# Transformer layer: latent attention, recurrent RWKV heads, memory attention, output projection

A Trainium2 kernel in Tile, and a series of changes to it. Each change is traced through the code, then its result is given.

`phase_a` loads the input, scaled by `lng`, as a high and a low `F32R` part, `xh` and `xl`, and `mtile(i)` multiplies it by one 128-column weight tile of `order`, with three TensorE products per step in `mm3`. The results go to shift-mixed rows in `zm_d`, queries in `qx_d` and gates in `gate_d`. Before and between those tiles run sample attention over a page pool, the recurrent features and the recurrent segments, each in pools opened on the right side and dropped afterwards. `phase_m` attends to the memory, `phase_b` runs causal latent attention over the prompt, and `phase_c` projects the mixed heads kept in `mix_d`. Tile hands out the slots of each tag and sets the semaphores between engines and DMAs from the recorded accesses.

## The inputs

The reference program's inputs, by name, type and shape:

~~~text
x_prompt: float32 [1, 1024, 1024]
x_sample: float32 [8, 8, 1024]
mem_prompt: float32 [1, 256, 1024]
cache_ckv: float32 [1, 160, 128, 128]
cache_kpe: float32 [1, 160, 128, 32]
page_table: int32 [8, 16]
state_wkv: float32 [1, 8, 4, 64, 64]
state_shift: float32 [1, 8, 896]
cache_mem_k: float32 [1, 8, 256, 4, 64]
cache_mem_v: float32 [1, 8, 256, 4, 64]
ln_g: float32 [1, 1024]
w_in: float32 [1, 1024, 2592]
q_norm_g: float32 [1, 256]
kv_norm_g: float32 [1, 128]
w_uq: float32 [1, 256, 8, 96]
w_uk: float32 [1, 128, 8, 64]
w_uv: float32 [1, 128, 8, 64]
shift_mu: float32 [1, 896]
w0: float32 [1, 256]
w_up: float32 [1, 64, 256]
a0: float32 [1, 256]
a_up: float32 [1, 64, 256]
k_k: float32 [1, 256]
k_a: float32 [1, 256]
r_k: float32 [1, 4, 64]
lnx_g: float32 [1, 256]
lnx_b: float32 [1, 256]
mem_norm_g: float32 [1, 1024]
w_mem_kv: float32 [1, 1024, 2, 4, 64]
w_out: float32 [1, 1024, 1024]
final_g: float32 [1024]
~~~

## The kernel

This version passes the check below. Parts that the changes do not touch are left out, as marked.

~~~python
from contextlib import ExitStack
import numpy as np
import concourse.bass as bass
import concourse.tile as tile
from concourse import mybir
from concourse.bass import ds
F32 = mybir.dt.float32
F32R = mybir.dt.float32r
BF16 = mybir.dt.bfloat16
I32 = mybir.dt.int32
AF = mybir.ActivationFunctionType
ALU = mybir.AluOpType
AX = mybir.AxisListType
PSUM = bass.MemoryType.PSUM
P = 128
D = 1024
SEQ = 1024
NS = 64
NT = SEQ + NS
DB, DT = 8, 8
KT = D // P
N_MEM = 256
PAST = 2048
PAGES = 16
RMS_EPS = 1e-6
GN_EPS = 64e-5
MLA_SCALE = 96.0 ** -0.5
NEG = -1e30
CH = [(0, 368), (368, 728), (728, 1088)]
E05 = float(np.exp(-0.5))
O_CQ, O_CKV, O_KR, O_GM, O_Z, O_GR, O_QX, O_GX = 0, 256, 384, 416, 928, 1824, 2080, 2336
def consts():
# ... lines 33 to 37 left out
    pos = np.concatenate([np.arange(SEQ), PAST + np.tile(np.arange(DT), DB)]).astype(f)
# ... lines 39 to 96 left out
def layouts(a):
    A = {k: np.asarray(v) for k, v in a.items()}
# ... lines 99 to 103 left out
    def mt(c0, n):
        return w[:, c0:c0 + n * P].reshape(KT, P, n, P).transpose(2, 1, 0, 3)
    o["wz"], o["wgr"], o["wqx"] = mt(O_Z, 7), mt(O_GR, 2), mt(O_QX, 2)
    o["wg"] = np.concatenate([mt(O_GM, 4), mt(O_GX, 2)], 0)
    o["wnat"] = w[:, :O_GM].reshape(KT, P, O_GM).transpose(1, 0, 2)
    o["lng"] = A["ln_g"][0].reshape(KT, P).T
    o["mng"] = A["mem_norm_g"][0].reshape(KT, P).T
    o["mem"] = A["mem_prompt"][0]
    o["memT"] = A["mem_prompt"][0].T.reshape(KT, P, N_MEM)
    o["wmem"] = A["w_mem_kv"][0].reshape(KT, P, 512)
    o["qng"] = A["q_norm_g"][0].reshape(2, P).T
# ... lines 115 to 127 left out
    o["wa"] = np.concatenate([A["w_up"][0], A["a_up"][0]], 0)
    hv = lambda n: A[n].reshape(2, P).T
    o["hv"] = np.stack([hv(n) for n in ("w0", "a0", "k_k", "k_a", "r_k", "lnx_g", "lnx_b")], 1)
    o["sshT"] = A["state_shift"][0].reshape(DB, 7, P).transpose(2, 1, 0)
# ... lines 132 to 140 left out
    o["fg"] = np.broadcast_to(A["final_g"][None], (P, D))
    return {k: np.ascontiguousarray(v) for k, v in o.items()}
OUTS = [
    ("y_prompt", (1, SEQ, D)), ("y_sample", (DB, DT, D)),
# ... lines 145 to 150 left out
def mm3(nc, out, lh, ll, rh, rl, start, stop):
    nc.tensor.matmul(out, lhsT=lh, rhs=rh, start=start, stop=False)
    nc.tensor.matmul(out, lhsT=lh, rhs=rl, start=False, stop=False)
    nc.tensor.matmul(out, lhsT=ll, rhs=rh, start=False, stop=stop)
def build(tc, A, dbg=None, upto=99):
    nc = tc.nc
    g = K()
    with ExitStack() as ctx:
        per = ctx.enter_context(tc.tile_pool(name="per", bufs=1))
        g.ident = per.tile([P, P], F32, name="ident")
        g.gate_d = tc.dram_tile([8, P, NT], F32, name="gate_d")
        g.mix_d = tc.dram_tile([8, P, NT], F32, name="mix_d")
        g.qx_d = tc.dram_tile([2, P, NT], F32, name="qx_d")
        g.zm_d = tc.dram_tile([7, P, NT], F32, name="zm_d")
        g.lat_d = tc.dram_tile([4, P, SEQ], F32, name="lat_d")
        g.kr_d = tc.dram_tile([5, P, 2, 4, P], F32, name="kr_d")
        g.rw_d = tc.dram_tile([5, P, 6, 256], F32, name="rw_d")
        g.mix_s = per.tile([P, 4, NS], F32, name="mix_s")
        g.cqs = per.tile([P, 2, NS], F32, name="cqs")
        g.cks = per.tile([P, NS], F32, name="cks")
        g.ckn = per.tile([NS, P], F32, name="ckn")
        g.kps = per.tile([32, NS], F32, name="kps")
        g.dC = per.tile([P, 2, 24], F32, name="dC")
        g.nn = per.tile([P, 2, 17], F32, name="nn")
        rsb, rps = phase_a(tc, A, g)
        rps.release()
        rsb.release()
        mq, mps = phase_m(tc, A, g)
        phase_b(tc, A, g)
        mps.release()
        mq.release()
        phase_c(tc, A, g)
def phase_a(tc, A, g):
    nc = tc.nc
    ident = g.ident
    with ExitStack() as ctx:
        sp = ctx.enter_context(tc.tile_pool(name="p1", bufs=1))
        zp = sp
        pm = ctx.enter_context(tc.tile_pool(name="p1ps", bufs=1, space=PSUM))
        mm = lambda: pm.tile([P, 512], F32, name="mm", tag="mm", bufs=5)
        def right(name):
            q = tc.alloc_tile_pool(name=name, bufs=1, side="right")
            v = tc.alloc_tile_pool(name=name + "ps", bufs=1, side="right", space=PSUM)
            return q, v, lambda: v.tile([P, 512], F32, name="ax", tag="ax", bufs=3)
        def drop(q, v):
            v.release()
            q.release()
        np_, nps, pt = right("nat")
        lng = sp.tile([P, KT], F32, name="lng")
        nc.sync.dma_start(out=lng, in_=A["lng"])
        xh = sp.tile([P, KT, NT], F32R, name="xh")
        xl = sp.tile([P, KT, NT], F32R, name="xl")
        ss = sp.tile([P, 9], F32, name="ss")
        inv = sp.tile([P, 9], F32, name="inv")
        rep = sp.tile([P, NT], F32, name="rep")
        nc.vector.memset(ss, 1.0)
        wr = {}
        def wload(key, src):
            t = sp.tile([P, KT, P], F32, name="wr", tag="wr", bufs=2)
            nc.sync.dma_start(out=t, in_=src)
            wr[key] = t
        order = ([("z", j, "wz", j) for j in range(7)] + [("g", 6 + j, "wgr", j) for j in range(2)]
                 + [("qx", j, "wqx", j) for j in range(2)] + [("g", j, "wg", j) for j in (4, 5, 0, 1, 2, 3)])
        mpow = sp.tile([P, 1], F32, name="mpow")
        nc.vector.memset(mpow, -0.5)
        eps = sp.tile([P, 1], F32, name="eps")
        nc.vector.memset(eps, RMS_EPS)
        def rsqrt(out, ssum, n, cols):
            nc.gpsimd.tensor_scalar(out=out, in0=ssum, scalar1=1.0 / n, scalar2=RMS_EPS, op0=ALU.mult, op1=ALU.add)
            nc.gpsimd.tensor_tensor(out=out, in0=out, in1=mpow.broadcast_to([P, cols]), op=ALU.pow)
        TT = [(0, 2), (3, 5), (6, 8)]
        for ci, (a, b) in enumerate(CH):
            for k in range(KT):
                xs = np_.tile([P, 368], F32, name="xs", tag="xs", bufs=4)
                nc.sync.dma_start(out=xs[:, :b - a], in_=A["xT"][k, :, a:b])
                nc.scalar.activation(out=xh[:, k, a:b], in_=xs[:, :b - a], func=AF.Copy, scale=lng[:, k:k + 1])
                nc.vector.scalar_tensor_tensor(out=xl[:, k, a:b], in0=xs[:, :b - a], scalar=lng[:, k:k + 1],
                                               in1=xh[:, k, a:b].bitcast(F32), op0=ALU.mult, op1=ALU.subtract)
            if ci == 0:
                nc.sync.dma_start(out=ident, in_=A["ident"])
                nw = nat_weights(nc, A, np_)
            t0, t1 = TT[ci]
            for t in range(t0, t1 + 1):
                n = P if t < 8 else NS
                xn = np_.tile([P, D], F32, name="xn", tag="xn", bufs=1)
                nc.sync.dma_start(out=xn[:n], in_=A["xn"][t * P:t * P + n])
# ... lines 237 to 239 left out
            for t in range(t0, t1 + 1):
                bc = np_.tile([P, P], F32, name="bc", tag="bc", bufs=2)
                nc.gpsimd.tensor_copy(out=bc, in_=inv[:, t:t + 1].broadcast_to([P, P]))
                nc.tensor.transpose(ps[:, (t - t0) * P:(t - t0 + 1) * P], bc, ident)
            w = min(NT - t0 * P, (t1 + 1 - t0) * P)
            nc.scalar.copy(out=rep[:, t0 * P:t0 * P + w], in_=ps[:, :w])
        natural(tc, A, g, np_, mm, pt, xh, xl, inv, rsqrt, nw)
        drop(np_, nps)
        mu = sp.tile([P, 7], F32, name="mu")
        nc.sync.dma_start(out=mu, in_=A["mu"])
        omu = sp.tile([P, 7], F32, name="omu")
        nc.vector.tensor_scalar(out=omu, in0=mu, scalar1=-1.0, scalar2=1.0, op0=ALU.mult, op1=ALU.add)
        ssh = sp.tile([P, 7, 8], F32, name="ssh")
        nc.sync.dma_start(out=ssh, in_=A["sshT"])
        shc = sp.tile([P, 7, 9], F32, name="shc")
        def split_w(key, scale):
            raw = wr.pop(key)
            wh = sp.tile([P, KT, P], F32R, name="wh", tag="wh", bufs=2)
            wl = sp.tile([P, KT, P], F32R, name="wl", tag="wl", bufs=2)
            if scale == 1.0:
                nc.gpsimd.tensor_copy(out=wh, in_=raw)
                nc.vector.tensor_tensor(out=wl, in0=raw, in1=wh.bitcast(F32), op=ALU.subtract)
            else:
                nc.scalar.mul(out=wh, in_=raw, mul=scale)
                nc.vector.scalar_tensor_tensor(out=wl, in0=raw, scalar=scale, in1=wh.bitcast(F32),
                                               op0=ALU.mult, op1=ALU.subtract)
            return wh, wl
        def mtile(i):
            kind, j, src, sj = order[i]
            if i not in wr:
                wload(i, A[src][sj])
            if i + 1 < len(order):
                wload(i + 1, A[order[i + 1][2]][order[i + 1][3]])
            wh, wl = split_w(i, {"z": 1.0, "qx": 0.125}.get(kind, 0.5))
            if kind == "z":
                zt = zp.tile([P, 1 + SEQ + 72], F32, name="zt", tag="zt", bufs=2)
                zs = zt[:, 1 + SEQ:].rearrange("p (b n) -> p b n", n=9)
                nc.gpsimd.memset(zt[:, 0:1], 0.0)
                nc.gpsimd.tensor_copy(out=zs[:, :, 0], in_=ssh[:, j])
            for (a, b) in CH:
                ps = mm()
                for k in range(KT):
                    mm3(nc, ps[:, :b - a], wh[:, k], wl[:, k], xh[:, k, a:b], xl[:, k, a:b], k == 0, k == KT - 1)
                pb = min(b, SEQ)
                if kind == "z":
                    nc.vector.tensor_tensor(out=zt[:, 1 + a:1 + pb], in0=ps[:, :pb - a], in1=rep[:, a:pb], op=ALU.mult)
                    if b > SEQ:
                        nc.vector.tensor_tensor(
                            out=zs[:, :, 1:9], in0=ps[:, SEQ - a:b - a].rearrange("p (b n) -> p b n", n=8),
                            in1=rep[:, SEQ:NT].rearrange("p (b n) -> p b n", n=8), op=ALU.mult)
                elif kind == "qx":
                    g2 = zp.tile([P, 368], F32, name="g2", tag="g2", bufs=2)
                    nc.vector.tensor_tensor(out=g2[:, :b - a], in0=ps[:, :b - a], in1=rep[:, a:b], op=ALU.mult)
                    nc.sync.dma_start(out=g.qx_d[j, :, a:b], in_=g2[:, :b - a])
                else:
                    g2 = zp.tile([P, 368], F32, name="g2", tag="g2", bufs=2)
                    nc.vector.tensor_tensor(out=g2[:, :b - a], in0=ps[:, :b - a], in1=rep[:, a:b], op=ALU.mult)
                    th = zp.tile([P, 368], F32, name="th", tag="th", bufs=2)
                    nc.scalar.activation(out=th[:, :b - a], in_=g2[:, :b - a], func=AF.Tanh)
                    gs = zp.tile([P, 368], F32, name="gs", tag="gs", bufs=2)
                    dst = gs[:, :b - a]
                    nc.vector.scalar_tensor_tensor(out=dst, in0=th[:, :b - a], scalar=1.0, in1=g2[:, :b - a],
                                                   op0=ALU.add, op1=ALU.mult)
                    nc.sync.dma_start(out=g.gate_d[j, :, a:b], in_=dst)
            if kind == "z":
                nc.gpsimd.tensor_copy(out=shc[:, j, 0:1], in_=zt[:, SEQ:SEQ + 1])
                nc.gpsimd.tensor_copy(out=shc[:, j, 1:9], in_=zs[:, :, 8])
                zm = zp.tile([P, NT + 8], F32, name="zm", tag="zm", bufs=2)
                nc.scalar.activation(out=zm, in_=zt[:, 0:NT + 8], func=AF.Copy, scale=mu[:, j:j + 1])
                nc.vector.scalar_tensor_tensor(out=zm, in0=zt[:, 1:NT + 9], scalar=omu[:, j:j + 1], in1=zm,
                                               op0=ALU.mult, op1=ALU.add)
                nc.sync.dma_start(out=g.zm_d[j, :, 0:SEQ], in_=zm[:, 0:SEQ])
                nc.sync.dma_start(out=g.zm_d[j, :, SEQ:NT].rearrange("p (b n) -> p b n", n=8),
                                  in_=zm[:, SEQ:].rearrange("p (b n) -> p b n", n=9)[:, :, 1:9])
        q, v, bank = right("smp")
        mla_sample(tc, A, g, q, bank)
        for i in range(7):
            mtile(i)
        drop(q, v)
        q, v, bank = right("ew")
        sh = q.tile([9, 7 * P], F32, name="sh")
        for a, b in ((0, 4), (4, 7)):
# ... lines 322 to 330 left out
        for i in range(7, 10):
            mtile(i)
        drop(q, v)
        q, v, _ = right("rw")
        rwkv_setup(tc, A, g, q)
        for s in list(range(8)) + [None]:
            rwkv_seg(tc, A, g, q, v, s)
        for i in range(10, len(order)):
            mtile(i)
    return q, v
def nat_weights(nc, A, sp):
    W = O_GM
    nh = sp.tile([P, KT, W], F32R, name="nh")
    nl = sp.tile([P, KT, W], F32R, name="nl")
    for k in range(KT):
        r = sp.tile([P, W], F32, name="nr", tag="nr", bufs=1)
        nc.sync.dma_start(out=r, in_=A["wnat"][:, k])
        nc.gpsimd.tensor_copy(out=nh[:, k], in_=r)
        nc.vector.tensor_tensor(out=nl[:, k], in0=r, in1=nh[:, k].bitcast(F32), op=ALU.subtract)
    return nh, nl
def natural(tc, A, g, sp, mm, pt, xh, xl, inv, rsqrt, nw):
    nc = tc.nc
    ident = g.ident
    W = O_GM
    nh, nl = nw
    kvg = sp.tile([P, P], F32, name="kvg")
    nc.sync.dma_start(out=kvg, in_=A["kvg"])
    qng = sp.tile([P, 2], F32, name="qng")
    nc.sync.dma_start(out=qng, in_=A["qng"])
    rk = sp.tile([P, 9, 64], F32, name="rk")
    nc.sync.dma_start(out=rk, in_=A["ropek"])
    for t in range(9):
        n = P if t < 8 else NS
        c = slice(t * P, t * P + n)
        ps = mm()
        for k in range(KT):
            mm3(nc, ps[:n, :W], xh[:, k, c], xl[:, k, c], nh[:, k], nl[:, k], k == 0, k == KT - 1)
        nt = sp.tile([P, W], F32, name="nt", tag="nt", bufs=2)
        nc.scalar.activation(out=nt[:n], in_=ps[:n, :W], func=AF.Copy, scale=inv[:n, t:t + 1])
        jk = sp.tile([P, 256], F32, name="jk", tag="jk", bufs=2)
        s2 = sp.tile([P, 2], F32, name="s2", tag="s2", bufs=3)
# ... lines 372 to 377 left out
        cn = sp.tile([P, 256 + 128 + 128], F32, name="cn", tag="cn", bufs=2)
# ... lines 379 to 382 left out
        t1 = sp.tile([P, 32], F32, name="t1", tag="t1", bufs=2)
        nc.gpsimd.tensor_tensor(out=t1[:n, 0:16], in0=nt[:n, 400:416], in1=rk[:n, t, 32:48], op=ALU.mult)
        nc.gpsimd.tensor_tensor(out=t1[:n, 16:32], in0=nt[:n, 384:400], in1=rk[:n, t, 48:64], op=ALU.mult)
        t2 = sp.tile([P, 32], F32, name="t2", tag="t2", bufs=2)
# ... lines 387 to 393 left out
        if t < 8:
            nc.sync.dma_start(out=A["ckv_p"][0, 0, c], in_=cn[:, 256:384])
            nc.sync.dma_start(out=A["kpe_p"][0, 0, c], in_=cn[:, 384:416])
            lt = sp.tile([P, 4, P], F32, name="lt", tag="lt", bufs=2)
# ... lines 398 to 409 left out
def rwkv_vectors(tc, A, sp):
    nc = tc.nc
    r = K()
    hv = sp.tile([P, 7, 2], F32, name="hv")
    nc.sync.dma_start(out=hv, in_=A["hv"])
    r.wa = sp.tile([P, 256], F32, name="wa")
    nc.sync.dma_start(out=r.wa, in_=A["wa"])
    r.ones = sp.tile([P, 1], F32, name="rones")
    nc.vector.memset(r.ones, 1.0)
    r.scan = sp.tile([P, 512], BF16, name="rscan")
    nc.vector.memset(r.scan, 1.0)
    nc.vector.memset(r.scan.rearrange("p (a b) -> p a b", b=64)[:, :, 0:1], 0.0)
    r.scan8 = sp.tile([P, 128], BF16, name="rscan8")
    nc.vector.memset(r.scan8, 1.0)
    nc.vector.memset(r.scan8.rearrange("p (a b) -> p a b", b=8)[:, :, 0:1], 0.0)
    c = sp.tile([P, 8, 2], F32, name="rwc")
    r.c = c
    W0, A0, KK, KA, RK, LG, LB = range(7)
    sc = lambda o, i, a, b: nc.vector.tensor_scalar(out=c[:, o], in0=hv[:, i], scalar1=a, scalar2=b, op0=ALU.mult,
                                                    op1=ALU.add)
    sc(0, W0, 0.5, 0.0)
    sc(1, A0, 0.5, 0.0)
    sc(2, KA, 0.5, 0.0)
    sc(3, KA, -0.5, 1.0)
    sc(4, KK, -0.5, 0.0)
    r.kk = hv[:, KK]
    blk = sp.tile([P, P], F32, name="rblk")
    nc.sync.dma_start(out=blk, in_=A["blk"])
    r.blk = sp.tile([P, 2, P], F32, name="rblk2")
    for hp in range(2):
        nc.vector.tensor_scalar_mul(r.blk[:, hp], blk, hv[:, RK, hp:hp + 1])
    return r
def rwkv_features(tc, A, g, r, sp, bank, s):
    nc = tc.nc
    smp = s is None
    N = 64 if smp else 256
    L = 8 if smp else 64
    nch = N // 64
    T = lambda shape, tag, bufs=1, dt=F32: sp.tile(shape, dt, name="r_" + tag, tag=tag, bufs=bufs)
    ga = lambda t, n: t.rearrange("p (a n) -> p a n", n=n)
    H = (slice(0, 64), slice(64, 128))
# ... lines 451 to 495 left out
    KR = T([P, 2, 4, 128], "KR", 2)[:, :, :nch]
# ... lines 497 to 520 left out
def rwkv_setup(tc, A, g, sp):
    nc = tc.nc
    r = K()
    g.rw = r
    for n, shp in (("maskA", [P, 2, 2, 64]), ("maskC", [P, 2, 64]), ("bm", [P, 6]), ("delta", [P, 2, 2, 16]),
                   ("eye2", [P, 64]), ("tb", [P, 8]), ("hv", [P, 7, 2])):
        t = sp.tile(shp, F32, name="c_" + n)
        nc.sync.dma_start(out=t, in_=A[n])
        setattr(r, n, t)
    r.lg, r.lb = r.hv[:, 5], r.hv[:, 6]
    r.mh = sp.tile([P, 1], F32, name="rmh")
    nc.vector.memset(r.mh, -0.5)
    r.S = None
def rwkv_seg(tc, A, g, sp, ps, s):
# ... lines 535 to 539 left out
    N = 64 * nch
    n2 = 2 * nch
    mi = 1 if smp else 0
    T = lambda shape, tag, bufs=1, dt=F32: sp.tile(shape, dt, name="r_" + tag, tag=tag, bufs=bufs)
    bank = lambda: ps.tile([P, 512], F32, name="rwps", tag="rw", bufs=2)
    ga = lambda t, n: t.rearrange("p (a n) -> p a n", n=n)
    H = (slice(0, 64), slice(64, 128))
    HP = [(hp, ch) for hp in range(2) for ch in range(nch)]
    i, c0, t0 = (4, 0, 0) if smp else (s // 2, 2 * (s % 2), 128 * (s % 2))
    tok = SEQ if smp else s * N
    KR = T([P, 2, 2, 128], "KR", 2)[:, :, :nch]
# ... lines 551 to 560 left out
    AK = T([P, 4, 128], "AK", 2)[:, :n2]
# ... lines 562 to 579 left out
    F = T([P, 4, 32], "F")
# ... lines 581 to 589 left out
    NA = T([P, 544], "NA")
# ... lines 591 to 629 left out
    Z = T([P, 4, 64], "Z", 2)[:, :n2]
    nc.scalar.copy(out=Z, in_=pz)
    def prod(lhs, rhs):
        p = prodt(64)
        for c in range(n2):
            for h in H:
                nc.tensor.matmul(p[h, c], lhsT=lhs[h, c], rhs=rhs[h, c], start=True, stop=True)
        return p
    if not smp:
        for lv in range(2):
            C = T([P, 4, 64], "C", 2)
# ... lines 641 to 649 left out
            Z = Z1
            if lv == 0:
                Tm = T1
    GH = T([P, 4, 128], "GH", 2)[:, :n2]
# ... lines 654 to 659 left out
    ytile = ps.tile([P, 512], F32, name="rwy", tag="rwy", bufs=1)
# ... lines 661 to 663 left out
    else:
        MQ = T([P, 4, 128], "MQ", 2)
# ... lines 666 to 674 left out
        for ch in range(nch):
            S = r.S
# ... lines 677 to 729 left out
def rwkv_sample_state(tc, A, g, sp, bank, T, KR, nat, AK, GH, py):
# ... lines 731 to 733 left out
    H = (slice(0, 64), slice(64, 128))
# ... lines 735 to 740 left out
    for hp in range(2):
        X = {}
# ... lines 743 to 754 left out
        Q = T([P, 64], "sQ")
# ... lines 756 to 780 left out
def mem_kv(tc, A, g, sp, bank):
    nc = tc.nc
    ident = g.ident
    mng = sp.tile([P, KT], F32, name="mng")
    nc.sync.dma_start(out=mng, in_=A["mng"])
    ss = sp.tile([P, 2], F32, name="mss")
    mh = sp.tile([P, 1], F32, name="mmh")
    nc.vector.memset(mh, -0.5)
    for t in range(2):
        xn = sp.tile([P, D], F32, name="mxn", tag="a4", bufs=3)
        nc.sync.dma_start(out=xn, in_=A["mem"][t * P:(t + 1) * P])
        nc.scalar.activation(out=xn, in_=xn, func=AF.Square, accum_out=ss[:, t:t + 1])
    nc.gpsimd.tensor_scalar(out=ss, in0=ss, scalar1=1.0 / D, scalar2=RMS_EPS, op0=ALU.mult, op1=ALU.add)
    nc.gpsimd.tensor_tensor(out=ss, in0=ss, in1=mh.broadcast_to([P, 2]), op=ALU.pow)
    pk = [bank() for _ in range(2)]
    for k in range(KT):
        mr = sp.tile([P, N_MEM], F32, name="mr", tag="xg", bufs=2)
        nc.sync.dma_start(out=mr, in_=A["memT"][k])
        mth = sp.tile([P, N_MEM], F32R, name="mth", tag="xqh", bufs=2)
        mtl = sp.tile([P, N_MEM], F32R, name="mtl", tag="xql", bufs=2)
        nc.scalar.activation(out=mth, in_=mr, func=AF.Copy, scale=mng[:, k:k + 1])
        nc.vector.scalar_tensor_tensor(out=mtl, in0=mr, scalar=mng[:, k:k + 1], in1=mth.bitcast(F32),
                                       op0=ALU.mult, op1=ALU.subtract)
        wr = sp.tile([P, 512], F32, name="mwr", tag="a2", bufs=4)
        nc.sync.dma_start(out=wr, in_=A["wmem"][k])
        wh = sp.tile([P, 512], F32R, name="mwh", tag="a2", bufs=4)
        wl = sp.tile([P, 512], F32R, name="mwl", tag="a2", bufs=4)
        nc.gpsimd.tensor_copy(out=wh, in_=wr)
        nc.vector.tensor_tensor(out=wl, in0=wr, in1=wh.bitcast(F32), op=ALU.subtract)
        for t in range(2):
            c = slice(t * P, (t + 1) * P)
            mm3(nc, pk[t], mth[:, c], mtl[:, c], wh, wl, k == 0, k == KT - 1)
    kv = sp.tile([P, 2, 256], F32, name="mkv")
    kn = sp.tile([P, 2, 256], F32, name="mkn", tag="a2", bufs=4)
    for t in range(2):
        nc.scalar.activation(out=kn[:, t], in_=pk[t][:, :256], func=AF.Copy, scale=ss[:, t:t + 1])
        nc.scalar.activation(out=kv[:, t], in_=pk[t][:, 256:], func=AF.Copy, scale=ss[:, t:t + 1])
        nc.sync.dma_start(out=A["memk"].rearrange("a b m h k -> (a b m) (h k)")[t * P:(t + 1) * P], in_=kn[:, t])
        nc.sync.dma_start(out=A["memv"].rearrange("a b m h k -> (a b m) (h k)")[t * P:(t + 1) * P], in_=kv[:, t])
    bdh = sp.tile([P, 2, 512], F32R, name="bdh")
    bdl = sp.tile([P, 2, 512], F32R, name="bdl")
    nc.gpsimd.memset(bdh.bitcast(F32), 0.0)
    nc.gpsimd.memset(bdl.bitcast(F32), 0.0)
    pt = bank().rearrange("p (a m) -> p a m", a=2)
    for hp in range(2):
        for t in range(2):
            nc.tensor.transpose(pt[:, hp, t * P:(t + 1) * P], kn[:, t, hp * P:(hp + 1) * P], ident)
    for h in range(2):
        q, c = slice(h * 64, h * 64 + 64), slice(h * 256, h * 256 + 256)
        nc.scalar.copy(out=bdh[q, :, c], in_=pt[q])
        nc.vector.tensor_tensor(out=bdl[q, :, c], in0=pt[q], in1=bdh[q, :, c].bitcast(F32), op=ALU.subtract)
    return kv, bdh, bdl
def mem_prompt(tc, A, g, sp, bank, kv, bdh, bdl):
    nc = tc.nc
    ident = g.ident
    for qb in range(8):
        c = slice(qb * P, (qb + 1) * P)
        qh = sp.tile([P, 2, P], F32R, name="xqh", tag="xqh", bufs=2)
        ql = sp.tile([P, 2, P], F32R, name="xql", tag="xql", bufs=2)
        qr = sp.tile([P, 2, P], F32, name="xqr", tag="xqr", bufs=2)
        nc.sync.dma_start(out=qr, in_=g.qx_d[:, :, c].rearrange("j p n -> p j n"))
        nc.gpsimd.tensor_copy(out=qh, in_=qr)
        nc.gpsimd.tensor_tensor(out=ql, in0=qr, in1=qh.bitcast(F32), op=ALU.subtract)
        gt = sp.tile([P, 2, P], F32, name="xg", tag="xg", bufs=2)
        nc.sync.dma_start(out=gt, in_=g.gate_d[4:6, :, c].rearrange("j p n -> p j n"))
        nm = sp.tile([P, 4], F32, name="xnm", tag="xnm", bufs=2)
        sm = sp.tile([P, 4], F32, name="xsm", tag="xsm", bufs=2)
        Pt = sp.tile([P, 4, 256], F32, name="xP", tag="a4", bufs=3)
        for hp in range(2):
            ps = bank()
            mm3(nc, ps, qh[:, hp], ql[:, hp], bdh[:, hp], bdl[:, hp], True, True)
            nc.vector.tensor_reduce(out=nm[:, 2 * hp:2 * hp + 2], in_=ps.rearrange("p (h m) -> p h m", h=2), axis=AX.X,
                                    op=ALU.max, negate=True)
            for h in range(2):
                i = 2 * hp + h
                nc.scalar.activation(out=Pt[:, i], in_=ps[:, h * 256:(h + 1) * 256], func=AF.Exp,
                                     bias=nm[:, i:i + 1], accum_out=sm[:, i:i + 1])
        nc.vector.reciprocal(out=sm, in_=sm)
        rb = sp.tile([P, 4, 64], F32, name="xrb", tag="xrb", bufs=2)
        nc.gpsimd.tensor_copy(out=rb, in_=sm.unsqueeze(2).broadcast_to([P, 4, 64]))
        po = bank()
        for hp in range(2):
            nc.tensor.transpose(po[:, hp * P:(hp + 1) * P], rb[:, 2 * hp:2 * hp + 2].rearrange("p a b -> p (a b)"), ident)
        for hp in range(2):
            pt = bank().rearrange("p (h m q) -> p h m q", h=2, m=2)
            for h in range(2):
                for m in range(2):
                    nc.tensor.transpose(pt[:, h, m], Pt[:, 2 * hp + h, m * P:(m + 1) * P], ident)
            PT = sp.tile([P, 2, 2, P], F32, name="xPT", tag="a2", bufs=4)
            if hp:
                nc.scalar.copy(out=PT, in_=pt)
            else:
                nc.vector.tensor_copy(out=PT, in_=pt)
            for m in range(2):
                for h in range(2):
                    i = 2 * hp + h
                    nc.tensor.matmul(po[h * 64:h * 64 + 64, 256 + hp * P:256 + (hp + 1) * P],
                                     lhsT=kv[:, m, i * 64:(i + 1) * 64], rhs=PT[:, h, m],
                                     start=m == 0, stop=m == 1)
        po = po.rearrange("p (a b q) -> p a b q", a=2, b=2)
        nc.vector.tensor_tensor(out=gt, in0=po[:, 0], in1=gt, op=ALU.mult)
        nc.vector.tensor_tensor(out=gt, in0=po[:, 1], in1=gt, op=ALU.mult)
        nc.sync.dma_start(out=g.mix_d[6:8, :, c].rearrange("j p n -> p j n"), in_=gt)
def mem_sample(tc, A, g, sp, bank):
    nc = tc.nc
    ident = g.ident
    gt = sp.tile([P, 2, NS], F32, name="sgt")
    nc.sync.dma_start(out=gt, in_=g.gate_d[4:6, :, SEQ:NT].rearrange("j p n -> p j n"))
    qs = sp.tile([P, 2, NS], F32, name="qxs")
    nc.sync.dma_start(out=qs, in_=g.qx_d[:, :, SEQ:NT].rearrange("j p n -> p j n"))
    qb = sp.tile([P, 2, 8, 4, 8], F32, name="sqb", tag="a2", bufs=4)
    nc.gpsimd.memset(qb, 0.0)
    for hp in range(2):
        for h in range(2):
            q = slice(h * 64, h * 64 + 64)
            nc.gpsimd.tensor_copy(out=qb[q, hp, :, 2 * hp + h],
                                  in_=qs[q, hp].rearrange("p (b t) -> p b t", t=8))
    po = g.po_s = bank()
    for gr in range(2):
        ps = bank()
        for i in range(4):
            b = gr * 4 + i
            kt = sp.tile([P, 2, 256], F32, name="skt", tag="a2", bufs=4)
            nc.sync.dma_start(out=kt, in_=A["mkT"][b])
            for hp in range(2):
                nc.tensor.matmul(ps[i * 32:(i + 1) * 32, :256], lhsT=qb[:, hp, b].rearrange("p h t -> p (h t)"),
                                 rhs=kt[:, hp], start=hp == 0, stop=hp == 1, tile_position=(0, i * 32))
        nm = sp.tile([P, 2], F32, name="snm", tag="snm", bufs=2)
        nc.vector.tensor_reduce(out=nm[:, 0:1], in_=ps[:, :256], axis=AX.X, op=ALU.max, negate=True)
        Pt = sp.tile([P, 256], F32, name="sP", tag="sP", bufs=1)
        nc.scalar.activation(out=Pt, in_=ps[:, :256], func=AF.Exp, bias=nm[:, 0:1], accum_out=nm[:, 1:2])
        nc.vector.reciprocal(out=nm[:, 1:2], in_=nm[:, 1:2])
        nc.vector.tensor_scalar_mul(Pt, Pt, nm[:, 1:2])
        pt = bank()
        for m in range(2):
            nc.tensor.transpose(pt[:, m * P:(m + 1) * P], Pt[:, m * P:(m + 1) * P], ident)
        PT = sp.tile([P, 2, 4, 4, 8], F32, name="sPT", tag="sPT", bufs=1)
        nc.vector.tensor_copy(out=PT.rearrange("p m b h t -> p (m b h t)"), in_=pt[:, :256])
        for i in range(4):
            b = gr * 4 + i
            vt = sp.tile([P, 2, 256], F32, name="svt", tag="a2", bufs=4)
            nc.sync.dma_start(out=vt, in_=A["mv"][b])
            for hp in range(2):
                for h in range(2):
                    j = 2 * hp + h
                    for m in range(2):
                        nc.tensor.matmul(po[h * 64:h * 64 + 64, hp * 64 + b * 8:hp * 64 + b * 8 + 8],
                                         lhsT=vt[:, m, j * 64:(j + 1) * 64], rhs=PT[:, m, i, j],
                                         start=m == 0, stop=m == 1)
    nc.vector.tensor_tensor(out=gt, in0=po[:, :128].rearrange("p (a n) -> p a n", a=2), in1=gt, op=ALU.mult)
    nc.sync.dma_start(out=g.mix_d[6:8, :, SEQ:NT].rearrange("j p n -> p j n"), in_=gt)
def mla_sample(tc, A, g, sp, bank):
    nc = tc.nc
    ident = g.ident
    fl = lambda t: t.rearrange("p h t -> p (h t)")
    css = sp.tile([P, 2, NS], F32, name="css")
    nc.sync.dma_start(out=css, in_=A["cs"][:, :, SEQ:NT].rearrange("a p n -> p a n"))
    sel = sp.tile([P, 2, 32], F32, name="sel")
    nc.sync.dma_start(out=sel, in_=A["sel"])
    wuk = sp.tile([P, 4, P], F32, name="wukT")
    nc.sync.dma_start(out=wuk, in_=A["wukT"])
    smask = sp.tile([P, 4, 64], F32, name="smask")
    nc.sync.dma_start(out=smask, in_=A["smask"])
    ptab = sp.tile([1, DB * PAGES], I32, name="ptab")
    nc.sync.dma_start(out=ptab, in_=A["pt"])
    pq = bank().rearrange("p (a h n) -> p a h n", a=2, h=4)
    for hp in range(4):
        w = sp.tile([P, 2, 256], F32, name="swq", tag="a2", bufs=4)
# ... lines 949 to 953 left out
    Q = sp.tile([P, 2, 4, NS], F32, name="sQs", tag="a2", bufs=4)
    for a in range(2):
        nc.vector.tensor_tensor(out=Q[:, a], in0=pq[:, a], in1=css[:, a].unsqueeze(1).broadcast_to([P, 4, NS]),
                                op=ALU.mult)
    qpe = sp.tile([P, 4, 8, 8, 8], F32, name="sqpe")
    nc.gpsimd.memset(qpe, 0.0)
    qlat = sp.tile([P, 8, 8, 8], F32, name="sqlat")
    bht = lambda t, a: t.rearrange("p b (h a) t -> p b h a t", a=2)[:, :, :, a]
    hbt = lambda t: t.rearrange("p (h b t) -> p b h t", h=4, b=8)
    for a in range(2):
        pp, pl = bank(), bank()
        for rep in range(4):
            nc.tensor.matmul(pp[rep * 32:(rep + 1) * 32, :256], lhsT=sel[:, a],
                             rhs=Q[:, a].rearrange("p h n -> p (h n)"), start=True, stop=True,
                             tile_position=(0, rep * 32))
        for hp in range(4):
            q = slice(a * 64, a * 64 + 64)
            nc.tensor.matmul(pl[:, hp * 64:(hp + 1) * 64], lhsT=wuk[q, hp], rhs=Q[q, a, hp], start=True, stop=True)
        for rep in range(4):
            q = slice(rep * 32, rep * 32 + 32)
            nc.vector.tensor_copy(out=bht(qpe[q, rep], a), in_=hbt(pp[q, :256]))
        nc.vector.tensor_copy(out=bht(qlat, a), in_=hbt(pl[:, :256]))
    nm = sp.tile([P, 4, 5], F32, name="smx")
    sm = sp.tile([P, 4, 5], F32, name="ssm")
    on = sp.tile([P, 4, P], F32, name="son")
    Pn = sp.tile([P, 4, 64], F32, name="sPn")
# ... lines 980 to 991 left out
    PTn = sp.tile([64, 4, P], F32, name="sPTn", tag="a2", bufs=4)
# ... lines 993 to 999 left out
    oT = sp.tile([P, 8, 8, 8], F32, name="soT")
    for q in range(4):
        po = bank()
        for qd in range(4):
            pg = []
            for i in range(2):
                f = sp.tile([P, 4 * 288 + 4], F32, name="pg", tag="pg", bufs=6)
# ... lines 1007 to 1009 left out
                for j in range(4):
                    v = nc.sync.value_load(ix[0:1, j:j + 1], min_val=0, max_val=A["pool"].shape[0] - 1)
                    nc.sync.dma_start(out=t[:, j], in_=A["pool"][ds(v, 1)].rearrange("o p c -> (o p) c"))
                pg.append(t)
            ps = bank()
            for i in range(2):
                b, rows = 2 * q + i, slice(i * 64, i * 64 + 64)
                nc.tensor.matmul(ps[rows], lhsT=fl(qlat[:, b]), rhs=pg[i][:, :, 0:128], start=True, stop=False)
            psv = ps.rearrange("p (g k n) -> p g k n", g=4, k=4)
            for kb in range(4):
                for i in range(2):
                    b, rows = 2 * q + i, slice(i * 64, i * 64 + 64)
                    nc.tensor.matmul(psv[rows, :, kb], lhsT=fl(qpe[:, kb, b]), rhs=pg[i][:, :, 256:288], start=False,
                                     stop=kb == 3)
            nc.vector.tensor_reduce(out=nm[:, q, qd:qd + 1], in_=ps, axis=AX.X, op=ALU.max, negate=True)
            Pt = sp.tile([P, 512], F32, name="spP", tag="spP", bufs=2)
# ... lines 1026 to 1029 left out
            PT = sp.tile([P, 4, P], F32, name="spPT", tag="spPT", bufs=2)
            nc.scalar.copy(out=PT, in_=pt.rearrange("p (a b) -> p a b", a=4))
            for j in range(4):
                for i in range(2):
                    nc.tensor.matmul(po[i * 64:i * 64 + 64, qd * P:(qd + 1) * P], lhsT=PT[:, j, i * 64:i * 64 + 64],
                                     rhs=pg[i][:, j, 128:256], start=j == 0, stop=j == 3)
        m = sp.tile([P, 2], F32, name="scm", tag="scm", bufs=2)
        w = sp.tile([P, 5], F32, name="scw", tag="scw", bufs=2)
        ws = sp.tile([P, 5], F32, name="scs", tag="scs", bufs=2)
# ... lines 1039 to 1044 left out
        oc = sp.tile([P, 5, P], F32, name="soc", tag="a4", bufs=3)
# ... lines 1046 to 1053 left out
    wuv = sp.tile([P, 512], F32, name="swuv", tag="a2", bufs=4)
# ... lines 1055 to 1061 left out
def mla_prompt(tc, A, g, sp, ps):
    nc = tc.nc
    ident = g.ident
    bank = lambda: ps.tile([P, 512], F32, name="mb", tag="mb", bufs=5)
    CH2 = [(0, 512), (512, 1024)]
    idb = sp.tile([P, P], BF16, name="idb")
    nc.vector.tensor_copy(out=idb, in_=ident)
    cm = sp.tile([P, P], F32, name="cmf")
    nc.sync.dma_start(out=cm, in_=A["causal"])
    cmb = sp.tile([P, P], BF16, name="cmb")
    nc.vector.tensor_copy(out=cmb, in_=cm)
    cs = sp.tile([P, 2, SEQ], F32, name="cs")
    nc.sync.dma_start(out=cs, in_=A["cs"][:, :, 0:SEQ].rearrange("a p n -> p a n"))
    def wsplit(name, src, shape, tag, bufs):
        raw = sp.tile(shape, F32, name=name + "r", tag="wraw", bufs=2)
        nc.sync.dma_start(out=raw, in_=src)
        h = sp.tile(shape, F32R, name=name + "h", tag=tag + "h", bufs=bufs)
        l = sp.tile(shape, F32R, name=name + "l", tag=tag + "l", bufs=bufs)
        nc.gpsimd.tensor_copy(out=h, in_=raw)
        nc.vector.tensor_tensor(out=l, in0=raw, in1=h.bitcast(F32), op=ALU.subtract)
        return h, l
    lat = []
    for j in range(3):
        f = sp.tile([P, SEQ], F32, name="latr", tag="mP", bufs=3)
        nc.sync.dma_start(out=f, in_=g.lat_d[j])
        h = sp.tile([P, SEQ], F32R, name=f"lath{j}")
        l = sp.tile([P, SEQ], F32R, name=f"latl{j}")
# ... lines 1089 to 1092 left out
    kpT = sp.tile([P, SEQ], F32, name="kpT", tag="mP", bufs=3)
    nc.sync.dma_start(out=kpT, in_=g.lat_d[3])
    wkh, wkl = wsplit("wuk", A["wuk"], [P, 512], "wuk", 1)
    kh = [sp.tile([P, SEQ], F32R, name=f"keh{a}") for a in range(2)]
    kl = [sp.tile([P, SEQ], F32R, name=f"kel{a}") for a in range(2)]
# ... lines 1098 to 1101 left out
    for hp in range(4):
        if hp % 2 == 0:
            wvh, wvl = wsplit("wuv", A["wuv"][:, hp * P:(hp + 2) * P], [P, 256], "wuv", 1)
            V = sp.tile([P, 8, 256], F32, name="V", tag="V", bufs=1)
# ... lines 1106 to 1122 left out
        for a in range(2):
            h_ = sp.tile([P, SEQ], F32R, name="qeh", tag="qeh", bufs=2)
            l_ = sp.tile([P, SEQ], F32R, name="qel", tag="qel", bufs=2)
            for (c0, c1) in CH2:
# ... lines 1127 to 1130 left out
                f = sp.tile([P, 512], F32, name="qf", tag="qf", bufs=2)
# ... lines 1132 to 1136 left out
        for qb in range(8):
            c = slice(qb * P, (qb + 1) * P)
            n = (qb + 1) * P
            nm = sp.tile([P, 2, 3], F32, name="mnm", tag="mnm", bufs=3)
            sm = sp.tile([P, 2, 2], F32, name="msm", tag="msm", bufs=3)
            if qb % 2 == 0:
                po = bank().rearrange("p (a q n) -> p a q n", a=2, q=2)
                gt = sp.tile([P, 2, P], F32, name="mg", tag="mg", bufs=2)
# ... lines 1145 to 1147 left out
            for a in range(2):
                ss = []
                for i in range(nb):
# ... lines 1151 to 1154 left out
                    s = bank()
                    nc.tensor.matmul(s[:, :w], lhsT=qh[a][:, c], rhs=kh[a][:, c0:c0 + w], start=True, stop=False)
                    nc.tensor.matmul(s[:, :w], lhsT=qh[a][:, c], rhs=kl[a][:, c0:c0 + w], start=False, stop=False)
                    nc.tensor.matmul(s[:, :w], lhsT=ql[a][:, c], rhs=kh[a][:, c0:c0 + w], start=False, stop=not last)
                    if last:
                        nc.tensor.matmul(s[:, m - P:m], lhsT=idb, rhs=cmb, start=False, stop=True)
# ... lines 1161 to 1166 left out
                Pt = sp.tile([P, SEQ], F32, name="mP", tag="mP", bufs=3)
# ... lines 1168 to 1175 left out
            rb = sp.tile([P, 2, 64], F32, name="mrb", tag="mrb", bufs=2)
            nc.gpsimd.tensor_copy(out=rb, in_=sm.unsqueeze(2).broadcast_to([P, 2, 64]))
            nc.tensor.transpose(po[:, 0, qb % 2], rb.rearrange("p a b -> p (a b)"), ident)
            for k0 in range(0, qb + 1, 4):
                k1 = min(qb + 1, k0 + 4)
                PTs = []
                for a in range(2):
# ... lines 1183 to 1185 left out
                    PT = sp.tile([P, 512], F32, name="mPT", tag="mPT", bufs=4)
# ... lines 1187 to 1200 left out
def phase_b(tc, A, g):
    with ExitStack() as ctx:
        sp = ctx.enter_context(tc.tile_pool(name="p3", bufs=1))
        ps = ctx.enter_context(tc.tile_pool(name="p3ps", bufs=1, space=PSUM))
        mla_prompt(tc, A, g, sp, ps)
def phase_m(tc, A, g):
    q = tc.alloc_tile_pool(name="mem", bufs=1, side="right")
    v = tc.alloc_tile_pool(name="memps", bufs=1, side="right", space=PSUM)
    bank = lambda: v.tile([P, 512], F32, name="ax", tag="ax", bufs=3)
    kv, bdh, bdl = mem_kv(tc, A, g, q, bank)
    mem_prompt(tc, A, g, q, bank, kv, bdh, bdl)
    mem_sample(tc, A, g, q, bank)
    return q, v
def phase_c(tc, A, g):
    with ExitStack() as ctx:
        sp = ctx.enter_context(tc.tile_pool(name="p4", bufs=1))
        ps = ctx.enter_context(tc.tile_pool(name="p4ps", bufs=1, space=PSUM))
        out_proj(tc, A, g, sp, ps)
def out_proj(tc, A, g, sp, ps):
    nc = tc.nc
    fg = sp.tile([P, D], F32, name="fg")
    nc.sync.dma_start(out=fg, in_=A["fg"])
    mh = sp.tile([P, 1], F32, name="fmh")
    nc.vector.memset(mh, -0.5)
    woh = sp.tile([P, 8, D], F32R, name="woh")
    wol = sp.tile([P, 8, D], F32R, name="wol")
    for c in range(8):
        raw = sp.tile([P, D], F32, name="wor", tag="wor", bufs=2)
        nc.sync.dma_start(out=raw, in_=A["wout"][:, c])
        nc.gpsimd.tensor_copy(out=woh[:, c], in_=raw)
        nc.vector.tensor_tensor(out=wol[:, c], in0=raw, in1=woh[:, c].bitcast(F32), op=ALU.subtract)
    yp = A["y_prompt"].rearrange("a t d -> (a t) d")
    ys = A["y_sample"].rearrange("a t d -> (a t) d")
    for t in range(9):
        n = P if t < 8 else NS
        c = slice(t * P, t * P + n)
        mxh = sp.tile([P, 8, P], F32R, name="mxh", tag="mxh", bufs=2)
        mxl = sp.tile([P, 8, P], F32R, name="mxl", tag="mxl", bufs=2)
        mx = sp.tile([P, 8, P], F32, name="mx", tag="mx", bufs=2)
        if t < 8:
            nc.sync.dma_start(out=mx, in_=g.mix_d[:, :, c].rearrange("j p n -> p j n"))
        else:
            gt = sp.tile([P, 4, NS], F32, name="gts")
# ... lines 1244 to 1246 left out
        nc.scalar.copy(out=mxh[:, :, :n], in_=mx[:, :, :n])
        nc.vector.tensor_tensor(out=mxl[:, :, :n], in0=mx[:, :, :n], in1=mxh[:, :, :n].bitcast(F32), op=ALU.subtract)
        x = sp.tile([P, D], F32, name="xr", tag="xr", bufs=2)
        nc.sync.dma_start(out=x[:n], in_=A["xn"][c])
        for half in range(2):
            p = ps.tile([P, 512], F32, name="op", tag="op", bufs=4)
# ... lines 1253 to 1256 left out
        jk = sp.tile([P, D], F32, name="fj", tag="fj", bufs=2)
        s2 = sp.tile([P, 1], F32, name="fs", tag="fs", bufs=3)
# ... lines 1259 to 1263 left out
def kernel(**inputs):
# ... lines 1265 to 1269 left out
    for k, v in arrays.items():
        aps[k] = nc.dram_tensor("in_" + k, v.shape, mybir.dt.from_np(v.dtype), kind="ExternalInput").ap()
        feed["in_" + k] = v
    for k, s in OUTS:
        aps[k] = nc.dram_tensor("out_" + k, s, F32, kind="ExternalOutput").ap()
# ... lines 1275 to 1279 left out
~~~

## The check

Each version is built for the chip and then run in the instruction-level simulator with its race detector on. The run must end, and the outputs must be finite and agree with the reference within bounds. A version can fail by a data race (a PSUM bank conflict among them), a semaphore race, a deadlock, NaN or inf, wrong values, a read of memory that it has not written, or a refusal by the build. The simulator fills memory that was never written with NaN and refuses most reads of bytes that still belong to an earlier tile. Tile gives a tile its slot at its first write; tiles of one tag take their slots in the order in which the code first writes them, while other ready work may be reordered; a deadlock over slots is found when the kernel is built.

## Change 1, to the kernel above

This one passes the check and is taken as given; some later changes start from it.

~~~diff
--- before.py
+++ after.py
@@ -166,6 +166,7 @@
         g.kr_d = tc.dram_tile([5, P, 2, 4, P], F32, name="kr_d")
         g.rw_d = tc.dram_tile([5, P, 6, 256], F32, name="rw_d")
         g.mix_s = per.tile([P, 4, NS], F32, name="mix_s")
+        g.qxs = per.tile([P, 2, NS], F32, name="qxs")
         g.cqs = per.tile([P, 2, NS], F32, name="cqs")
         g.cks = per.tile([P, NS], F32, name="cks")
         g.ckn = per.tile([NS, P], F32, name="ckn")
@@ -173,12 +174,9 @@
         g.dC = per.tile([P, 2, 24], F32, name="dC")
         g.nn = per.tile([P, 2, 17], F32, name="nn")
         rsb, rps = phase_a(tc, A, g)
+        phase_b(tc, A, g)
         rps.release()
         rsb.release()
-        mq, mps = phase_m(tc, A, g)
-        phase_b(tc, A, g)
-        mps.release()
-        mq.release()
         phase_c(tc, A, g)
 def phase_a(tc, A, g):
     nc = tc.nc
@@ -209,8 +207,9 @@
             t = sp.tile([P, KT, P], F32, name="wr", tag="wr", bufs=2)
             nc.sync.dma_start(out=t, in_=src)
             wr[key] = t
-        order = ([("z", j, "wz", j) for j in range(7)] + [("g", 6 + j, "wgr", j) for j in range(2)]
-                 + [("qx", j, "wqx", j) for j in range(2)] + [("g", j, "wg", j) for j in (4, 5, 0, 1, 2, 3)])
+        order = ([("qx", j, "wqx", j) for j in range(2)] + [("g", j, "wg", j) for j in (4, 5)]
+                 + [("z", j, "wz", j) for j in range(7)] + [("g", 6 + j, "wgr", j) for j in range(2)]
+                 + [("g", j, "wg", j) for j in range(4)])
         mpow = sp.tile([P, 1], F32, name="mpow")
         nc.vector.memset(mpow, -0.5)
         eps = sp.tile([P, 1], F32, name="eps")
@@ -288,9 +287,7 @@
                             out=zs[:, :, 1:9], in0=ps[:, SEQ - a:b - a].rearrange("p (b n) -> p b n", n=8),
                             in1=rep[:, SEQ:NT].rearrange("p (b n) -> p b n", n=8), op=ALU.mult)
                 elif kind == "qx":
-                    g2 = zp.tile([P, 368], F32, name="g2", tag="g2", bufs=2)
-                    nc.vector.tensor_tensor(out=g2[:, :b - a], in0=ps[:, :b - a], in1=rep[:, a:b], op=ALU.mult)
-                    nc.sync.dma_start(out=g.qx_d[j, :, a:b], in_=g2[:, :b - a])
+                    nc.vector.tensor_tensor(out=g.qx[:, j, a:b], in0=ps[:, :b - a], in1=rep[:, a:b], op=ALU.mult)
                 else:
                     g2 = zp.tile([P, 368], F32, name="g2", tag="g2", bufs=2)
                     nc.vector.tensor_tensor(out=g2[:, :b - a], in0=ps[:, :b - a], in1=rep[:, a:b], op=ALU.mult)
@@ -311,9 +308,20 @@
                 nc.sync.dma_start(out=g.zm_d[j, :, 0:SEQ], in_=zm[:, 0:SEQ])
                 nc.sync.dma_start(out=g.zm_d[j, :, SEQ:NT].rearrange("p (b n) -> p b n", n=8),
                                   in_=zm[:, SEQ:].rearrange("p (b n) -> p b n", n=9)[:, :, 1:9])
+        q, v, bank = right("mem")
+        g.qx = q.tile([P, 2, NT], F32, name="qx")
+        for i in range(4):
+            mtile(i)
+        nc.gpsimd.tensor_copy(out=g.qxs, in_=g.qx[:, :, SEQ:NT])
+        kv, bdh, bdl = mem_kv(tc, A, g, q, bank)
+        mem_prompt(tc, A, g, q, bank, kv, bdh, bdl)
+        for i in range(4, 8):
+            mtile(i)
+        drop(q, v)
         q, v, bank = right("smp")
         mla_sample(tc, A, g, q, bank)
-        for i in range(7):
+        mem_sample(tc, A, g, q, bank)
+        for i in range(8, 13):
             mtile(i)
         drop(q, v)
         q, v, bank = right("ew")
@@ -328,9 +336,8 @@
         r = rwkv_vectors(tc, A, q)
         for s in (0, 1, 2, 3, None):
             rwkv_features(tc, A, g, r, q, bank, s)
-        for i in range(7, 10):
-            mtile(i)
         drop(q, v)
+        mtile(13)
         q, v, _ = right("rw")
         rwkv_setup(tc, A, g, q)
         for s in list(range(8)) + [None]:
@@ -837,10 +844,8 @@
         c = slice(qb * P, (qb + 1) * P)
         qh = sp.tile([P, 2, P], F32R, name="xqh", tag="xqh", bufs=2)
         ql = sp.tile([P, 2, P], F32R, name="xql", tag="xql", bufs=2)
-        qr = sp.tile([P, 2, P], F32, name="xqr", tag="xqr", bufs=2)
-        nc.sync.dma_start(out=qr, in_=g.qx_d[:, :, c].rearrange("j p n -> p j n"))
-        nc.gpsimd.tensor_copy(out=qh, in_=qr)
-        nc.gpsimd.tensor_tensor(out=ql, in0=qr, in1=qh.bitcast(F32), op=ALU.subtract)
+        nc.gpsimd.tensor_copy(out=qh, in_=g.qx[:, :, c])
+        nc.gpsimd.tensor_tensor(out=ql, in0=g.qx[:, :, c], in1=qh.bitcast(F32), op=ALU.subtract)
         gt = sp.tile([P, 2, P], F32, name="xg", tag="xg", bufs=2)
         nc.sync.dma_start(out=gt, in_=g.gate_d[4:6, :, c].rearrange("j p n -> p j n"))
         nm = sp.tile([P, 4], F32, name="xnm", tag="xnm", bufs=2)
@@ -886,15 +891,13 @@
     ident = g.ident
     gt = sp.tile([P, 2, NS], F32, name="sgt")
     nc.sync.dma_start(out=gt, in_=g.gate_d[4:6, :, SEQ:NT].rearrange("j p n -> p j n"))
-    qs = sp.tile([P, 2, NS], F32, name="qxs")
-    nc.sync.dma_start(out=qs, in_=g.qx_d[:, :, SEQ:NT].rearrange("j p n -> p j n"))
     qb = sp.tile([P, 2, 8, 4, 8], F32, name="sqb", tag="a2", bufs=4)
     nc.gpsimd.memset(qb, 0.0)
     for hp in range(2):
         for h in range(2):
             q = slice(h * 64, h * 64 + 64)
             nc.gpsimd.tensor_copy(out=qb[q, hp, :, 2 * hp + h],
-                                  in_=qs[q, hp].rearrange("p (b t) -> p b t", t=8))
+                                  in_=g.qxs[q, hp].rearrange("p (b t) -> p b t", t=8))
     po = g.po_s = bank()
     for gr in range(2):
         ps = bank()
@@ -1003,7 +1006,7 @@
         for qd in range(4):
             pg = []
             for i in range(2):
-                f = sp.tile([P, 4 * 288 + 4], F32, name="pg", tag="pg", bufs=6)
+                f = sp.tile([P, 4 * 288 + 4], F32, name="pg", tag="pg", bufs=3)
                 t, ix = f[:, :1152].rearrange("p (j c) -> p j c", j=4), f[0:1, 1152:].bitcast(I32)
                 n = (2 * q + i) * PAGES + qd * 4
                 nc.gpsimd.tensor_copy(out=ix, in_=ptab[0:1, n:n + 4])
@@ -1203,14 +1206,6 @@
         sp = ctx.enter_context(tc.tile_pool(name="p3", bufs=1))
         ps = ctx.enter_context(tc.tile_pool(name="p3ps", bufs=1, space=PSUM))
         mla_prompt(tc, A, g, sp, ps)
-def phase_m(tc, A, g):
-    q = tc.alloc_tile_pool(name="mem", bufs=1, side="right")
-    v = tc.alloc_tile_pool(name="memps", bufs=1, side="right", space=PSUM)
-    bank = lambda: v.tile([P, 512], F32, name="ax", tag="ax", bufs=3)
-    kv, bdh, bdl = mem_kv(tc, A, g, q, bank)
-    mem_prompt(tc, A, g, q, bank, kv, bdh, bdl)
-    mem_sample(tc, A, g, q, bank)
-    return q, v
 def phase_c(tc, A, g):
     with ExitStack() as ctx:
         sp = ctx.enter_context(tc.tile_pool(name="p4", bufs=1))
~~~

## Change 2, on top of change 1

~~~diff
--- before.py
+++ after.py
@@ -160,7 +160,6 @@
         g.ident = per.tile([P, P], F32, name="ident")
         g.gate_d = tc.dram_tile([8, P, NT], F32, name="gate_d")
         g.mix_d = tc.dram_tile([8, P, NT], F32, name="mix_d")
-        g.qx_d = tc.dram_tile([2, P, NT], F32, name="qx_d")
         g.zm_d = tc.dram_tile([7, P, NT], F32, name="zm_d")
         g.lat_d = tc.dram_tile([4, P, SEQ], F32, name="lat_d")
         g.kr_d = tc.dram_tile([5, P, 2, 4, P], F32, name="kr_d")
@@ -1006,7 +1005,7 @@
         for qd in range(4):
             pg = []
             for i in range(2):
-                f = sp.tile([P, 4 * 288 + 4], F32, name="pg", tag="pg", bufs=3)
+                f = sp.tile([P, 4 * 288 + 4], F32, name="pg", tag="pg", bufs=6)
                 t, ix = f[:, :1152].rearrange("p (j c) -> p j c", j=4), f[0:1, 1152:].bitcast(I32)
                 n = (2 * q + i) * PAGES + qd * 4
                 nc.gpsimd.tensor_copy(out=ix, in_=ptab[0:1, n:n + 4])
@@ -1206,6 +1205,14 @@
         sp = ctx.enter_context(tc.tile_pool(name="p3", bufs=1))
         ps = ctx.enter_context(tc.tile_pool(name="p3ps", bufs=1, space=PSUM))
         mla_prompt(tc, A, g, sp, ps)
+def phase_m(tc, A, g):
+    q = tc.alloc_tile_pool(name="mem", bufs=1, side="right")
+    v = tc.alloc_tile_pool(name="memps", bufs=1, side="right", space=PSUM)
+    bank = lambda: v.tile([P, 512], F32, name="ax", tag="ax", bufs=3)
+    kv, bdh, bdl = mem_kv(tc, A, g, q, bank)
+    mem_prompt(tc, A, g, q, bank, kv, bdh, bdl)
+    mem_sample(tc, A, g, q, bank)
+    return q, v
 def phase_c(tc, A, g):
     with ExitStack() as ctx:
         sp = ctx.enter_context(tc.tile_pool(name="p4", bufs=1))
~~~

The change removes the DRAM tile `qx_d`, raises the `pg` tag in `mla_sample` from three buffers to six, and adds a function `phase_m`. Two things are to be checked: whether the `smp` pool, with six `pg` buffers and the tiles of `mem_sample`, fits in SBUF beside `p1`, and whether no code that runs refers to `g.qx_d`.

Six `pg` slots of 1,156 floats take about 27.8 KB per partition. The other printed tiles of `mla_sample` take about 44 KB, and `mem_sample` adds `sgt`, `snm`, `sP` and `sPT`, about 2.6 KB; its `sqb`, `skt` and `svt` share the four `a2` slots. That makes about 74.4 KB for `smp`. `p1` holds about 125.6 KB and `per` 3.9 KB. The sum, about 204 KB, stays under the 208 KiB (212,992 bytes) that the Trainium skill's SBUF page gives as usable. PSUM is untouched by the diff: five `mm` banks and three `ax`.

The qx projections have one writer and two consumers. In `mtile` the branch `elif kind == "qx":` stores to `g.qx[:, j, a:b]`. `mem_prompt` splits `g.qx[:, :, c]` into `qh` and `ql`. `mem_sample` fills `qb` from `g.qxs`, copied out of `g.qx` before pool `mem` is dropped. `build` calls `phase_a`, `phase_b` and `phase_c`, so `phase_m` stays a definition, and its body does not name `qx_d`. The removed tile leaves none of them without its data.

Verdict: it passes the check.

Result: the version passed the check.

## Change 3, on top of change 1

~~~diff
--- before.py
+++ after.py
@@ -160,7 +160,6 @@
         g.ident = per.tile([P, P], F32, name="ident")
         g.gate_d = tc.dram_tile([8, P, NT], F32, name="gate_d")
         g.mix_d = tc.dram_tile([8, P, NT], F32, name="mix_d")
-        g.qx_d = tc.dram_tile([2, P, NT], F32, name="qx_d")
         g.zm_d = tc.dram_tile([7, P, NT], F32, name="zm_d")
         g.lat_d = tc.dram_tile([4, P, SEQ], F32, name="lat_d")
         g.kr_d = tc.dram_tile([5, P, 2, 4, P], F32, name="kr_d")
@@ -342,7 +341,7 @@
         rwkv_setup(tc, A, g, q)
         for s in list(range(8)) + [None]:
             rwkv_seg(tc, A, g, q, v, s)
-        for i in range(10, len(order)):
+        for i in range(14, len(order)):
             mtile(i)
     return q, v
 def nat_weights(nc, A, sp):
~~~

The change removes the DRAM tile `qx_d` and starts the closing `mtile` loop of `phase_a` at index 14 instead of 10. Two things are to be checked: whether the earlier calls run every index of `order` below 14 before its outputs are read, and whether the weights that `mtile(13)` loads as `wr[14]` stay intact until `mtile(14)` splits them.

`order` holds 17 entries: two `qx`, gates 4 and 5, seven `z`, gates 6 and 7, then gates 0 to 3. `range(4)`, `range(4, 8)`, `range(8, 13)` and `mtile(13)` run indices 0 to 13 once each. Entries 0 to 3 fill `g.qx` and `gate_d[4:6]` ahead of `mem_prompt`. Entries 4 to 10 write `zm_d` and `shc` before `right("ew")` opens. Entries 11 and 12 write gates 6 and 7 before `rwkv_seg`, and 13 writes gate 0. The loop adds 14 to 16, gates 1 to 3, before `phase_b`. The queries live in `g.qx` and `g.qxs`, so `qx_d` had no part in this.

`mtile(13)` loads `wr[14]` into one of the two `wr` slots of `p1`. Its readers are in `split_w(14)`, and Tile releases a tile only after all its accessors. `rwkv_setup` and `rwkv_seg` take tiles from `rw`, a separate pool, while `p1` stays open. `mtile(14)` finds the key, keeps the tile, and loads 15 into the slot that entry 13 left. The weights arrive whole.

Verdict: it passes the check.

Result: the version passed the check.

## Change 4, on top of change 2

~~~diff
--- before.py
+++ after.py
@@ -341,7 +341,7 @@
         rwkv_setup(tc, A, g, q)
         for s in list(range(8)) + [None]:
             rwkv_seg(tc, A, g, q, v, s)
-        for i in range(10, len(order)):
+        for i in range(14, len(order)):
             mtile(i)
     return q, v
 def nat_weights(nc, A, sp):
~~~

The change starts the closing `mtile` loop of `phase_a` at index 14 instead of 10. Two things are to be checked: whether the calls before the loop cover every index of `order` from 0 to 13 ahead of the readers of `zm_d`, `shc` and `gate_d`, and whether `wr[14]`, loaded in `mtile(13)`, still holds its weights when `mtile(14)` pops it.

Entries 4 to 10 of `order` are the seven `z` tiles. `range(4, 8)` runs the first four under pool `mem` and `range(8, 13)` the other three under `smp`, so all rows of `zm_d` and `shc` are written before `rwkv_features` is called. Entries 2 and 3, gates 4 and 5, run in `range(4)` ahead of `mem_prompt` and `mem_sample`. Entries 11 and 12, gates 6 and 7, end `range(8, 13)`, ahead of `rwkv_seg`. `mtile(13)` writes gate 0, and the loop's three calls, 14 to 16, write gates 1 to 3 before `phase_b` starts. Each of the 17 indices runs exactly once.

The call `wload(i + 1, ...)` inside `mtile(13)` fills a `wr` tile for key 14. Tag `wr` has two slots, and its sole allocator is `wload`, which `mtile` calls. The recurrent code in between draws on pool `rw`. Two later instructions read the tile: `nc.scalar.mul` and the `scalar_tensor_tensor` in `split_w(14)`. Its release waits for both. `mtile(14)` sees `14 in wr`, skips the first load, and puts entry 15 in the slot freed by entry 13, so the split reads entry 14's weights.

Verdict: it passes the check.

Result: the version passed the check.
